# A change to a kernel

A Trainium2 kernel in Tile for eight cores. Each change is traced through the code before it is run; then its result is given, and at the end why.

## The inputs

From the reference program:

~~~python
D_MODEL = 1024
BATCH = 1
SEQ = 512
DEPTH = 2
GRID_W = 64
N_FOURIER_GROUPS = 4
FOURIER_GROUP_DIM = 128
D_FOURIER = N_FOURIER_GROUPS * FOURIER_GROUP_DIM
N_Q_HEADS = 8
N_KV_HEADS = 2
HEAD_DIM = 64
D_ATTN = N_Q_HEADS * HEAD_DIM
D_KV = N_KV_HEADS * HEAD_DIM
ROPE_AXIS_DIM = HEAD_DIM // 2
ROPE_THETA = 10000.0
Q_BLOCK = 128
D_GATE = D_MODEL
SPLITS = [D_FOURIER,
          D_FOURIER + D_ATTN,
          D_FOURIER + D_ATTN + D_KV,
          D_FOURIER + D_ATTN + 2 * D_KV,
          D_FOURIER + D_ATTN + 2 * D_KV + D_GATE]
D_IN_PROJ = D_FOURIER + D_ATTN + 2 * D_KV + 2 * D_GATE
PEER_HEADS = 8
PEER_N_KEYS = 128
PEER_N_EXPERTS = PEER_N_KEYS * PEER_N_KEYS
PEER_TOPK = 16
PEER_QUERY_DIM = 256
PEER_HALF = PEER_QUERY_DIM // 2
PEER_TOKEN_BLOCK = 128
DEEPNORM_ALPHA = (2.0 * DEPTH) ** 0.25
DEEPNORM_BETA = (8.0 * DEPTH) ** -0.25
LN_EPS = 1e-5
RMS_EPS = 1e-6
kernel_name = "hybrid_fnet_gqa_peer_deepnorm_encoder"
_drawn_inputs = setup_float32
def setup_float32(seed: int = 0) -> dict:
    key = jax.random.key(0)
    ks = jax.random.split(key, 20)
    nrm = jax.random.normal
    f32 = jnp.float32
    x = nrm(ks[0], (BATCH, SEQ, D_MODEL), f32)
    ln0_g = 1.0 + 0.02 * nrm(ks[1], (D_MODEL,), f32)
    ln0_b = 0.02 * nrm(ks[2], (D_MODEL,), f32)
    w_in = nrm(ks[3], (DEPTH, D_MODEL, D_IN_PROJ), f32) * D_MODEL ** -0.5
    b_gate = 0.01 * nrm(ks[4], (DEPTH, 2, D_MODEL), f32)
    q_norm_g = 1.0 + 0.02 * nrm(ks[5], (DEPTH, HEAD_DIM), f32)
    k_norm_g = 1.0 + 0.02 * nrm(ks[6], (DEPTH, HEAD_DIM), f32)
    w_branch_fourier = nrm(ks[7], (DEPTH, D_FOURIER, D_MODEL), f32) * D_FOURIER ** -0.5
    w_branch_attn = nrm(ks[8], (DEPTH, D_ATTN, D_MODEL), f32) * D_ATTN ** -0.5
    w_out = nrm(ks[9], (DEPTH, D_MODEL, D_MODEL), f32) * (DEEPNORM_BETA * D_MODEL ** -0.5)
    ln1_g = 1.0 + 0.02 * nrm(ks[10], (DEPTH, D_MODEL), f32)
    ln1_b = 0.02 * nrm(ks[11], (DEPTH, D_MODEL), f32)
    peer_w_query = nrm(ks[12], (DEPTH, D_MODEL, PEER_HEADS * PEER_QUERY_DIM), f32) * D_MODEL ** -0.5
    peer_sub_keys = nrm(ks[13], (DEPTH, PEER_HEADS, 2, PEER_N_KEYS, PEER_HALF), f32) * PEER_HALF ** -0.5
    peer_u = nrm(ks[14], (DEPTH, PEER_N_EXPERTS, D_MODEL), f32) * D_MODEL ** -0.5
    peer_v = nrm(ks[15], (DEPTH, PEER_N_EXPERTS, D_MODEL), f32) * (DEEPNORM_BETA * PEER_HEADS ** -0.5)
    ln2_g = 1.0 + 0.02 * nrm(ks[16], (DEPTH, D_MODEL), f32)
    ln2_b = 0.02 * nrm(ks[17], (DEPTH, D_MODEL), f32)
    return {"x": x, "ln0_g": ln0_g, "ln0_b": ln0_b, "w_in": w_in, "b_gate": b_gate,
            "q_norm_g": q_norm_g, "k_norm_g": k_norm_g,
            "w_branch_fourier": w_branch_fourier, "w_branch_attn": w_branch_attn,
            "w_out": w_out, "ln1_g": ln1_g, "ln1_b": ln1_b,
            "peer_w_query": peer_w_query, "peer_sub_keys": peer_sub_keys,
            "peer_u": peer_u, "peer_v": peer_v, "ln2_g": ln2_g, "ln2_b": ln2_b}
def setup_float32(seed=0):
    import zlib
    import numpy as np
    out = dict(_drawn_inputs(seed))
    spreads = {}
    factors = {'b_gate': 8.0, 'q_norm_g': 8.0, 'k_norm_g': 8.0}
    for name, (base, spread) in spreads.items():
        noise = np.random.default_rng([zlib.crc32(name.encode()), seed]).standard_normal(out[name].shape)
        drawn = base * np.exp(spread * noise) if base else spread * noise
        out[name] = __import__('jax').numpy.asarray(drawn.astype(out[name].dtype))
    for name, factor in factors.items():
        out[name] = (out[name] * factor).astype(out[name].dtype)
    return out
def setup_inputs():
    return {k: jnp.asarray(v).astype(jnp.bfloat16) for k, v in setup_float32(0).items()}
~~~

## The kernel

This version passes the check below. Parts that the changes do not touch are left out, as marked.

~~~python
import numpy as np
import ml_dtypes
from concourse import mybir
import concourse.bass as bass
F32 = mybir.dt.float32
BF = mybir.dt.bfloat16
I32 = mybir.dt.int32
ACT = mybir.ActivationFunctionType
ALU = mybir.AluOpType
AX = mybir.AxisListType
GROUPS = [list(range(8))]
ALPHA = float((2.0 * 2) ** 0.25)
SHARD = ("core_a", "core_b", "hbm")
def input_shard_spec():
    return {
        "x": (None, SHARD, None),
        "peer_u": (None, SHARD, None),
        "peer_v": (None, SHARD, None),
    }
def _tables():
    s = np.arange(512)
    ang = 2 * np.pi * ((s[:, None] * s[None, :]) % 512) / 512
# ... lines 23 to 33 left out
    col = np.tile(np.arange(64, dtype=np.float32), 8)
# ... lines 35 to 39 left out
    sgn = np.tile(np.concatenate([-np.ones(16), np.ones(16)]), 2)[None]
    rope = np.stack([cos, sin * sgn], axis=1)
    rope = rope.reshape(512, 128)
    return (seq.astype(ml_dtypes.bfloat16), fd.astype(ml_dtypes.bfloat16), rope.astype(np.float32))
def kernel(tc, ins, outs):
    nc = tc.nc
    V, A, P, T = nc.vector, nc.scalar, nc.gpsimd, nc.tensor
# ... lines 47 to 50 left out
    ident_d = nc.inline_tensor(np.eye(128, dtype=ml_dtypes.bfloat16), name="identm")
    pid = nc.sync.partition_id()
    LG = "gelu_and_others"
    L6 = "natural_log_exp_and_others"
    import contextlib
    with contextlib.ExitStack() as st:
        cst = st.enter_context(tc.sbuf_pool(name="cst", bufs=1))
        grp = st.enter_context(tc.sbuf_pool(name="grp", bufs=4))
        wp = st.enter_context(tc.sbuf_pool(name="wp", bufs=1))
        wtp = st.enter_context(tc.sbuf_pool(name="wtp", bufs=1))
        big = st.enter_context(tc.sbuf_pool(name="big", bufs=2))
        ust = st.enter_context(tc.sbuf_pool(name="ust", bufs=2))
        vst = st.enter_context(tc.sbuf_pool(name="vst", bufs=2))
        oha = st.enter_context(tc.sbuf_pool(name="oha", bufs=2))
        ap_ = st.enter_context(tc.sbuf_pool(name="act", bufs=1))
        a2 = st.enter_context(tc.sbuf_pool(name="act2", bufs=2))
        a4 = st.enter_context(tc.sbuf_pool(name="act4", bufs=4))
        acc = st.enter_context(tc.psum_pool(name="acc", bufs=4))
        gps = st.enter_context(tc.psum_pool(name="gps", bufs=2))
        tpp = st.enter_context(tc.psum_pool(name="tpp", bufs=2))
        def PA(name, dt=F32, n=512):
            return acc.tile([128, n], dt, name=name, tag="acc")
        def PG(name, dt=F32, n=512):
            return gps.tile([128, n], dt, name=name, tag="gps")
        def PT(name, dt=BF, n=1024):
            return tpp.tile([128, n], dt, name=name, tag="tp")
        def after(dma, inst):
            tc.add_manual_dep(dma.ins, inst.ins.name, mybir.DependencyInfo(mybir.DependencyClass.Sync, mybir.DependencyReason.DATA), reason="load behind a send")
        st.enter_context(tc.manual_schedule(engines={mybir.EngineType.PE, mybir.EngineType.Activation, mybir.EngineType.DVE, mybir.EngineType.SP}))
        x_sb = vst.tile([64, 1024], BF, name="x_sb", tag="vs")
        nc.sync.dma_start(out=x_sb[:], in_=ins["x"][0])
        ident = cst.tile([128, 128], BF, name="ident")
        A.dma_start(out=ident[:], in_=ident_d[:])
        A.preload_act_table_set(L6)
        prm0_raw = cst.tile([16, 128], BF, name="prm0_raw")
        nc.sync.dma_start(out=prm0_raw[0:8, :], in_=ins["ln0_g"].rearrange("(a p) -> a p", p=128))
        P.dma_start(out=prm0_raw[8:16, :], in_=ins["ln0_b"].rearrange("(a p) -> a p", p=128))
        prm_raw = cst.tile([64, 128], BF, name="prm_raw")
        for i, n in enumerate(("ln1_g", "ln1_b", "ln2_g", "ln2_b")):
            P.dma_start(out=prm_raw[i * 16:i * 16 + 16, :], in_=ins[n].rearrange("l (a p) -> (l a) p", p=128))
        bg_raw = cst.tile([4, 128], BF, name="bg_raw")
        gqk = cst.tile([128, 2, 2, 64], BF, name="gqk")
        for l in range(2):
            P.dma_start(out=gqk[:, l, 0, :], in_=ins["q_norm_g"][l:l + 1, :].to_broadcast([128, 64]))
            P.dma_start(out=gqk[:, l, 1, :], in_=ins["k_norm_g"][l:l + 1, :].to_broadcast([128, 64]))
        wsrc = ins["w_in"]
        def load_wqk(l, dep=None):
            w = wsrc[l]
            wqk = wp.tile([128, 8, 640], BF, name="wqk")
            d = nc.sync.dma_start(out=wqk[:], in_=w[:, 512:1152].rearrange("(k p) c -> p k c", p=128))
            if dep is not None:
                after(d, dep)
            return wqk
        def load_front(l):
            w = wsrc[l]
            wf = wp.tile([128, 8, 128], BF, name="wf")
            nc.sync.dma_start(out=wf[:], in_=w[:, bass.ds(128 * (pid // 2), 128)].rearrange("(k p) c -> p k c", p=128))
            wv = wp.tile([128, 8, 64], BF, name="wv")
            nc.sync.dma_start(out=wv[:], in_=w[:, bass.ds(1152 + 64 * (pid // 4), 64)].rearrange("(k p) c -> p k c", p=128))
            return wv, wf
        def load_gates(l, dep=None):
            w = wsrc[l]
            wg = oha.tile([128, 8, 2, 128], BF, name="wg", tag="gsd")
            for g in range(2):
                d = nc.sync.dma_start(out=wg[:, :, g, :], in_=w[:, bass.ds(1280 + 1024 * g + 128 * pid, 128)].rearrange("(k p) c -> p k c", p=128))
                if dep is not None:
                    after(d, dep)
            return wg
        def load_mid(l, dep=None, between=None):
            wbo = big.tile([128, 16, 1024], BF, name="wbo", tag="big")
            wb = wbo[:, 0:8]
            wo = wbo[:, 8:16]
            for d in (nc.sync.dma_start(out=wb[0:64], in_=ins["w_branch_fourier"][l].rearrange("(r p) c -> p r c", p=64)),
                      nc.sync.dma_start(out=wb[64:128], in_=ins["w_branch_attn"][l].rearrange("(r p) c -> p r c", p=64))):
                if dep is not None:
                    after(d, dep)
            if between is not None:
                between()
            nc.sync.dma_start(out=wo, in_=ins["w_out"][l].rearrange("(k p) c -> p k c", p=128))
            return wb, wo
        wqk = load_wqk(0)
        fd_t = cst.tile([128, 128], BF, name="fd_t")
        rope_t = cst.tile([128, 2, 64], F32, name="rope_t")
        for h in range(2):
            nc.sync.dma_start(out=rope_t[h * 64:h * 64 + 64], in_=rope_d[bass.ds(64 * pid, 64), :].rearrange("p (a c) -> p a c", a=2))
        front = load_front(0)
        nc.sync.dma_start(out=fd_t[:], in_=fd_d[:, bass.ds(128 * (pid % 2), 128)])
        for l in range(2):
            nc.sync.dma_start(out=bg_raw[2 * l:2 * l + 2, :], in_=ins["b_gate"][l, :, bass.ds(128 * pid, 128)])
        def load_seq(dep=None):
            t = vst.tile([128, 4, 2, 512], BF, name="seq", tag="vs")
            d = nc.sync.dma_start(out=t[:], in_=seq_d[:].rearrange("p (a b c) -> p a b c", a=4, b=2))
            if dep is not None:
                after(d, dep)
            return t
        ones = cst.tile([128, 128], BF, name="ones")
        V.memset(ones[:], 1.0 / 1024.0)
        eps_ln = cst.tile([128, 1], F32, name="eps_ln")
        V.memset(eps_ln[:], 1e-5)
        eps_rms = cst.tile([128, 1], F32, name="eps_rms")
        V.memset(eps_rms[:], 1e-6)
        one_t = cst.tile([128, 1], F32, name="one_t")
        V.memset(one_t[:], 1.0)
        itr = cst.tile([128, 128, 8], BF, name="itr")
        P.iota(itr[:], pattern=[[1, 128], [0, 8]], base=0, channel_multiplier=0, allow_small_or_imprecise_dtypes=True)
        iti = cst.tile([128, 4, 128], I32, name="iti")
        P.iota(iti[:], pattern=[[0, 4], [1, 128]], base=0, channel_multiplier=0)
        prm0_ps = PT("prm0_ps")
        T.transpose(prm0_ps[:, :16], prm0_raw[:], ident[:16, :16])
        prm = cst.tile([128, 80], F32, name="prm")
        V.tensor_copy(prm[:, 0:16], prm0_ps[:, :16])
        nbg = cst.tile([128, 4], F32, name="nbg")
        def bc(col):
            return prm[:, col * 8:col * 8 + 8].unsqueeze(2).to_broadcast([128, 8, 64])
        def load_peer(l, dep=None):
            wq = wp.tile([128, 8, 256], BF, name="wq")
            d1 = nc.sync.dma_start(out=wq[:], in_=ins["peer_w_query"][l][:, bass.ds(256 * pid, 256)].rearrange("(k p) c -> p k c", p=128))
            kraw = wp.tile([128, 2, 128], BF, name="kraw")
            d2 = nc.sync.dma_start(out=kraw[:], in_=ins["peer_sub_keys"][l, bass.ds(pid, 1)].rearrange("h s k j -> k (h s) j"))
            if dep is not None:
                after(d1, dep)
                after(d2, dep)
            return wq, kraw
        def u_loader(l):
            uT = big.tile([128, 16, 8, 128], BF, name="uT", tag="big")
            src = ins["peer_u"][l].rearrange("(j p) d -> p j d", p=128)
            raw = {}
            def load(j2):
                raw[j2] = ust.tile([128, 2, 1024], BF, name="ur")
                nc.sync.dma_start(out=raw[j2][:], in_=src[:, 2 * j2:2 * j2 + 2, :])
            def steps(j0, j1, act=False):
                for j2 in range(j0, j1):
                    ur = raw.pop(j2)
                    for jj in range(2):
                        j = 2 * j2 + jj
                        pu = PT("pu")
                        for dt in range(8):
                            T.transpose(pu[:, dt * 128:dt * 128 + 128], ur[:, jj, dt * 128:dt * 128 + 128], ident[:])
                        if j % 2 == 1 or act:
                            A.copy(uT[:, j].rearrange("p a b -> p (a b)"), pu[:])
                        else:
                            V.tensor_copy(uT[:, j].rearrange("p a b -> p (a b)"), pu[:])
                    if j2 + 2 < 8:
                        load(j2 + 2)
            steps.load = load
            return uT, steps
        def load_v(l, d2, dep=None):
            v = vst.tile([128, 16, 256], BF, name="v", tag="vs")
            d = nc.sync.dma_start(out=v[:], in_=ins["peer_v"][l].rearrange("(j p) d -> p j d", p=128)[:, :, d2 * 256:d2 * 256 + 256])
            if dep is not None:
                after(d, dep)
            return v
        def rope_tables(l):
            E = V if l == 0 else P
            gc = ap_.tile([128, 5, 64], F32, name="gc")
            gs = ap_.tile([128, 5, 64], F32, name="gs")
            for ps_, h0, n, q in ((slice(0, 64), 0, 5, 0), (slice(64, 128), 0, 3, 0), (slice(64, 128), 3, 2, 1)):
                hs = slice(h0, h0 + n)
                E.tensor_tensor(gc[ps_, hs, :], rope_t[ps_, 0].unsqueeze(1).to_broadcast([64, n, 64]),
                                gqk[ps_, l, q, :].unsqueeze(1).to_broadcast([64, n, 64]), op=ALU.mult)
                for a in range(2):
                    for h in range(2):
                        o0 = a * 32 + h * 16
                        s0 = a * 32 + (1 - h) * 16
                        E.tensor_tensor(gs[ps_, hs, o0:o0 + 16], rope_t[ps_, 1, o0:o0 + 16].unsqueeze(1).to_broadcast([64, n, 16]),
                                        gqk[ps_, l, q, s0:s0 + 16].unsqueeze(1).to_broadcast([64, n, 16]), op=ALU.mult)
            return gc, gs
        def residual_ln(xres, o, gcol, split, full=True):
            z = ap_.tile([128, 8, 64], F32, name="z")
            zb = ap_.tile([128, 8, 64], BF, name="zb")
            sq = ap_.tile([128, 8, 64], BF, name="sq")
# ... lines 222 to 235 left out
            musq = ap_.tile([128, 64], F32, name="musq")
            A.activation(musq[:], mom[:, 0:64], ACT.Square)
            rs = ap_.tile([128, 64], F32, name="rs")
            zc = ap_.tile([128, 8, 64], F32, name="zc", tag="zc")
            x32 = a2.tile([128, 8, 64], F32, name="x32")
            xhi = a2.tile([128, 8, 64], BF, name="xhi")
            xlo = ap_.tile([128, 8, 64], BF, name="xlo") if split else None
            hs = (slice(0, 4), slice(4, 8))
            def pb(col, s):
                return prm[:, col * 8 + s.start:col * 8 + s.stop].unsqueeze(2).to_broadcast([128, 4, 64])
            V.tensor_tensor(zc[:, 0:4], z[:, 0:4], mom[:, 0:64].unsqueeze(1).to_broadcast([128, 4, 64]), op=ALU.subtract)
# ... lines 247 to 266 left out
        def allgather_x(xo, stream):
            xa = ap_.tile([128, 8, 8, 64], BF, name="xa")
            with tc.collective(replica_groups=GROUPS, shared_outs=[xa[:]], sems=1, stream=stream) as cc:
                inc = cc.remote_dma_broadcast_einops(xa[:].rearrange("p r k t -> p r (k t)"), xo[:].rearrange("p k t -> p (k t)"),
                                                     remote_sem=cc.sems[0], repeat="R p f -> S p R f")
                cc.wait_inc(cc.sems[0], inc, acquire=[xa[:]])
            return xa, cc.last_trigger
        px = PT("px")
# ... lines 275 to 281 left out
        uT, u_steps = u_loader(0)
        for l in range(2):
# ... lines 284 to 296 left out
            sqq = ap_.tile([128, 5, 64], F32, name="sqq", tag="zc")
            A.activation(sqq[:], pq3, ACT.Square)
            ra = oha.tile([128, 5, 64], F32, name="ra", tag="ohA")
            rb = oha.tile([128, 10, 2, 16], F32, name="rb", tag="ohB")
# ... lines 301 to 303 left out
            ss = ap_.tile([128, 5], F32, name="ss")
# ... lines 305 to 310 left out
            rr = oha.tile([128, 5, 64], F32, name="rr", tag="ohB")
            V.tensor_tensor(rr[:], ra[:], ss[:].unsqueeze(2).to_broadcast([128, 5, 64]), op=ALU.mult)
            hl = ap_.tile([128, 5, 2, 64], BF, name="hl")
            A.copy(hl[:, :, 0, :], rr[:])
            V.tensor_tensor(hl[:, :, 1, :], rr[:], hl[:, :, 0, :], op=ALU.subtract)
            vsb = ap_.tile([128, 4, 64], BF, name="vsb")
# ... lines 317 to 322 left out
            ycat = ap_.tile([128, 512], BF, name="ycat")
# ... lines 324 to 326 left out
            xf = ap_.tile([128, 512], BF, name="xf")
# ... lines 328 to 330 left out
            for h in range(8):
                b0 = 0 if h < 5 else 64
                T.transpose((pqT if h < 5 else pkT)[:, h * 64:h * 64 + 64], hl[b0:b0 + 64, h % 5].rearrange("p a c -> p (a c)"), ident[b0:b0 + 64, b0:b0 + 64])
            for i in range(4):
                for u in range(2):
                    T.transpose(pkT[u * 64:u * 64 + 64, 512 + i * 64:576 + i * 64], hl[64:128, 3 + i // 2, i % 2], ident[64:128, 64:128])
            sqk = oha.tile([128, 8, 3, 64], BF, name="sqk", tag="gsd")
            A.copy(sqk[:, 0:5, 0, :], pqT[:, 0:320].rearrange("p (s t) -> p s t", s=5))
            A.copy(sqk[:, 5:8, 0, :], pkT[:, 320:512].rearrange("p (s t) -> p s t", s=3))
            for kh in range(2):
                V.tensor_copy(sqk[:, 4 * kh:4 * kh + 4, 1:3, :], pkT[:, 512 + 128 * kh:640 + 128 * kh].rearrange("p (g t) -> p g t", g=2).unsqueeze(1).to_broadcast([128, 4, 2, 64]))
            rqk = grp.tile([128, 3, 8, 64], BF, name="rqk", tag="grt")
            with tc.collective(replica_groups=GROUPS, shared_outs=[rqk[:]], sems=1, stream="q") as cc:
                inc = cc.remote_dma_broadcast_einops(rqk[:], sqk[:], remote_sem=cc.sems[0], rearrange="R p S g t -> S p g R t")
                cc.wait_inc(cc.sems[0], inc, acquire=[rqk[:]])
            t_q = cc.last_trigger
            if l == 0:
                wb, wo = load_mid(0, t_q)
                wq, kraw = load_peer(0)
                u_steps.load(0)
                u_steps.load(1)
            else:
                wb, wo = mid1
            ge = grp.tile([128, 2, 512], F32, name="ge", tag="grt")
            gate = oha.tile([128, 2, 512], BF, name="gate", tag="ohA")
            def gate_mm(g):
                pg = PA("pg")
                for dt in range(8):
                    T.matmul(pg[:], wg[:, dt, g, :], xa[:, :, dt, :], start=(dt == 0), stop=(dt == 7))
                A.activation(ge[:, g, :], pg[:], ACT.Exp, bias=nbg[:, 2 * l + g:2 * l + g + 1], scale=-1.0)
# ... lines 361 to 365 left out
            for tt in range(4):
                T.matmul(pz[:, tt * 128:tt * 128 + 128], xf[:, tt * 128:tt * 128 + 128], fd_t[:], start=True, stop=True)
            zf = ap_.tile([128, 4, 128], BF, name="zf")
            A.copy(zf[:].rearrange("p a b -> p (a b)"), pz[:])
            gate_mm(0)
            pT = grp.tile([128, 4, 4, 128], BF, name="pT", tag="grt")
            sc = [None] * 4
            prs = [None] * 4
            def score(qt):
                psc = PA("psc")
                for g in range(2):
                    T.matmul(psc[:], rqk[:, 0, 2 * qt:2 * qt + 2, :].rearrange("p a b -> p (a b)"), rqk[:, 1 + g].rearrange("p a b -> p (a b)"), start=(g == 0), stop=(g == 1))
                sc[qt] = psc
            def smax(qt):
                nb = a2.tile([128, 1], F32, name="nb")
                V.tensor_reduce(nb[:], sc[qt][:], axis=AX.X, op=ALU.max, negate=True)
                pr = a4.tile([128, 512], BF, name="pr")
                rsum = a4.tile([128, 1], F32, name="rsum")
                A.activation(pr[:], sc[qt][:], ACT.Exp, bias=nb[:], accum_out=rsum[:])
                prs[qt] = (pr, rsum)
            def norm(qt):
                pr, rsum = prs[qt]
                V.reciprocal(rsum[:], rsum[:])
                V.tensor_scalar(pr[:], pr[:], rsum[:], None, op0=ALU.mult)
                pp = PG("pp", BF, 1024)
                for s4 in range(4):
                    T.transpose(pp[:, s4 * 128:s4 * 128 + 128], pr[:, s4 * 128:s4 * 128 + 128], ident[:])
                return pp
            def unload(qt, pp, act=False):
                (A.copy if act else V.tensor_copy)(pT[:, :, qt, :], pp[:, :512].rearrange("p (a b) -> p a b", a=4))
            for qt in range(4):
                score(qt)
# ... lines 398 to 404 left out
            for tt in range(4):
                for h in range(2):
                    T.matmul(pyf[:64, :], zf[:, tt, h * 64:h * 64 + 64], seq_t[:, tt, h, :], start=(tt == 0 and h == 0), stop=(tt == 3 and h == 1))
            unload(0, p0)
            p2 = norm(2)
            unload(1, p1, True)
            p3 = norm(3)
            A.copy(ycat[0:64, :], pyf[:64, :])
            unload(2, p2)
            unload(3, p3)
            gate_mm(1)
            pya = PA("pya")
            for s4 in range(4):
                T.matmul(pya[64:128, :], vsb[:, s4, :], pT[:, s4].rearrange("p a b -> p (a b)"), start=(s4 == 0), stop=(s4 == 3))
            A.copy(ycat[64:128, 0:256], pya[64:128, 0:256])
            V.tensor_copy(ycat[64:128, 256:512], pya[64:128, 256:512])
            yr = ap_.tile([128, 8, 64], BF, name="yr")
            with tc.collective(replica_groups=GROUPS, shared_outs=[yr[:]], sems=1, stream="y") as cc:
                inc = cc.remote_dma_broadcast_einops(yr[:], ycat[:].rearrange("p (s t) -> p s t", s=8), remote_sem=cc.sems[0], rearrange="R p S t -> S p R t")
                cc.wait_inc(cc.sems[0], inc, acquire=[yr[:]])
            V.tensor_scalar(ge[:], ge[:], 3.0e38, None, op0=ALU.min)
            for g in range(2):
                A.activation(ge[:, g, :], ge[:, g, :], ACT.Ln, bias=one_t[:])
                A.activation(gate[:, g, :], ge[:, g, :], ACT.Exp, scale=-1.0)
            gr = oha.tile([128, 8, 2, 64], BF, name="gr", tag="ohB")
            with tc.collective(replica_groups=GROUPS, shared_outs=[gr[:]], sems=1, stream="gate") as cc:
                inc = cc.remote_dma_broadcast_einops(gr[:], gate[:], remote_sem=cc.sems[0], rearrange="R p g (S t) -> S p R g t")
                cc.wait_inc(cc.sems[0], inc, acquire=[gr[:]])
            if l == 1:
                u_steps(5, 6)
            pbf = PA("pbf").__getitem__(slice(None)).rearrange("p (a b) -> p a b", a=8)
            pba = PA("pba").__getitem__(slice(None)).rearrange("p (a b) -> p a b", a=8)
            for dt in range(8):
                for r in range(8):
                    T.matmul(pbf[:, dt, :], wb[0:64, r, dt * 128:dt * 128 + 128], yr[0:64, r, :], start=(r == 0), stop=(r == 7))
                    T.matmul(pba[:, dt, :], wb[64:128, r, dt * 128:dt * 128 + 128], yr[64:128, r, :], start=(r == 0), stop=(r == 7))
            if l == 0:
                u_steps(0, 1)
            m1 = ap_.tile([128, 8, 64], BF, name="m1", tag="xf")
            m2 = ap_.tile([128, 8, 64], BF, name="m2", tag="zf")
            mx = ap_.tile([128, 8, 64], BF, name="mx", tag="xlo")
# ... lines 446 to 451 left out
            for dt in range(8):
                for k in range(8):
                    T.matmul(po[:, dt, :], wo[:, k, dt * 128:dt * 128 + 128], mx[:, k, :], start=(k == 0), stop=(k == 7))
            x1f, x1, _ = residual_ln(x32, po, 2 + l, False)
            tc.keep_in_program_order(A.preload_act_table_set(LG))
            xa1, t_x1 = allgather_x(x1, "x")
            kT = ap_.tile([128, 2, 128], BF, name="kT")
            pk = PT("pk")
            for i in range(2):
                T.transpose(pk[:, i * 128:i * 128 + 128], kraw[:, i, :], ident[:])
            V.tensor_copy(kT[:].rearrange("p a b -> p (a b)"), pk[:, :256])
            u_steps(*((1, 5) if l == 0 else (6, 8)))
            qT = ap_.tile([128, 2, 512], BF, name="qT", tag="z")
            for i in range(2):
                pqq = PA("pqq")
                for k in range(8):
                    T.matmul(pqq[:], wq[:, k, i * 128:i * 128 + 128], xa1[:, :, k, :], start=(k == 0), stop=(k == 7))
                if i == 0:
                    A.copy(qT[:, i, :], pqq[:])
                else:
                    V.tensor_copy(qT[:, i, :], pqq[:])
            s1 = grp.tile([128, 8, 128], F32, name="s1", tag="grt")
            s2 = grp.tile([128, 8, 128], F32, name="s2", tag="grt")
            for b in range(2):
                pss = PG("pss").__getitem__(slice(None)).rearrange("p (a b) -> p a b", a=4)
                for i in range(4):
                    tt = b * 2 + i // 2
                    T.matmul(pss[:, i, :], qT[:, i % 2, tt * 128:tt * 128 + 128], kT[:, i % 2, :], start=True, stop=True)
                V.scalar_tensor_tensor(s1[:, b * 4:b * 4 + 4].rearrange("p a b -> p (a b)").bitcast(I32), pss.rearrange("p a b -> p (a b)").bitcast(I32), -128,
                                       iti[:].rearrange("p a b -> p (a b)"), op0=ALU.bitwise_and, op1=ALU.bitwise_or)
            wt = wtp.tile([128, 16, 512], BF, name="wt")
            def u_mm(j0, j1):
                for j in range(j0, j1):
                    pu_ = PA("pact")
                    for dt in range(8):
                        T.matmul(pu_[:], uT[:, j, dt, :], xa1[:, :, dt, :], start=(dt == 0), stop=(dt == 7))
                    A.activation(wt[:, j, :], pu_[:], ACT.Gelu)
            if l == 1:
                vts = [load_v(l, 0, t_x1), load_v(l, 1, t_x1)]
            if l == 0:
                u_mm(0, 2)
                u_steps(5, 6, True)
                u_mm(2, 3)
                u_steps(6, 7, True)
                u_mm(3, 4)
                u_steps(7, 8, True)
                u_mm(4, 6)
                wqk = load_wqk(1, t_x1)
                front = load_front(1)
                mid1 = load_mid(1)
                vts = [load_v(l, 0), load_v(l, 1)]
                u0, (uT, u_steps) = uT, u_loader(1)
                u_steps.load(0)
                u_steps.load(1)
                uT1, uT = uT, u0
                wq, kraw = load_peer(1)
            else:
                u_mm(0, 6)
            tv = ap_.tile([128, 8, 16], F32, name="tv")
            for h4 in (range(0, 4), range(4, 8)):
                for i in h4:
                    V.max(tv[:, i, 0:8], s1[:, i, :])
                for i in h4:
                    V.match_replace(s2[:, i, :], tv[:, i, 0:8], s1[:, i, :], -3.0e38)
                for i in h4:
                    V.max(tv[:, i, 8:16], s2[:, i, :])
            ix = ap_.tile([128, 8, 16], I32, name="ix")
            tv_r, tv = tv, ap_.tile([128, 8, 16], F32, name="tvd")
            V.scalar_tensor_tensor(tv[:], tv_r[:], 0.0078125, tv_r[:, :, 0:1].to_broadcast([128, 8, 16]), op0=ALU.subtract, op1=ALU.subtract)
            V.tensor_scalar(ix[:], tv_r[:].bitcast(I32), 127, None, op0=ALU.bitwise_and)
            ixs = ap_.tile([128, 4, 16], I32, name="ixs")
            tv4 = tv[:].rearrange("p (h s) k -> p h s k", s=2)
            ix4 = ix[:].rearrange("p (h s) k -> p h s k", s=2)
            V.tensor_scalar(ixs[:], ix4[:, :, 0, :], 7, None, op0=ALU.logical_shift_left)
            NC_ = 54
            cv = ap_.tile([128, 4, NC_], F32, name="cv")
            ci = ap_.tile([128, 4, NC_], I32, name="ci")
            o = 0
            for (a0, na, nb_) in ((0, 1, 16), (1, 1, 8), (2, 2, 5), (4, 4, 3), (8, 8, 1)):
                n = na * nb_
                for h in range(4) if na > 1 and nb_ > 1 else (None,):
                    if h is None:
                        if na == 1:
                            i0v = tv4[:, :, 0, a0:a0 + 1].to_broadcast([128, 4, nb_])
# ... lines 536 to 557 left out
            t16 = ap_.tile([128, 4, 16], F32, name="t16")
            cv2 = ap_.tile([128, 4, NC_], F32, name="cv2", tag="ci")
# ... lines 560 to 565 left out
            ge16 = ap_.tile([128, 4, 16], F32, name="ge16")
            gsum = ap_.tile([128, 4], F32, name="gsum")
            th = ap_.tile([128, 4, 16], F32, name="th")
# ... lines 569 to 575 left out
            pay = ap_.tile([128, 4, 3, 16], BF, name="pay")
            i12 = ap_.tile([128, 2, 64], I32, name="i12")
# ... lines 578 to 586 left out
            psd = ap_.tile([48, 8, 64], BF, name="psd")
            V.tensor_copy(psd[:].rearrange("p s t -> p (s t)"), ppay[:48, :512])
            payT = ap_.tile([128, 3, 64], BF, name="payT")
            with tc.collective(replica_groups=GROUPS, shared_outs=[payT[:]], sems=1, stream="q") as cc:
                inc = cc.remote_dma_broadcast_einops(payT[:], psd[:], remote_sem=cc.sems[0], rearrange="R (q k) S t -> S (R k) q t", sizes={"k": 16})
                cc.wait_inc(cc.sems[0], inc, acquire=[payT[:]])
            grs = []
            wv_ = wt[:].rearrange("p j (r c t) -> p j r c t", r=8, c=4)
            def g_mult(c, jh):
                js = slice(jh * 8, jh * 8 + 8)
                V.tensor_tensor(wv_[:, js, :, c, :], wv_[:, js, :, c, :], grs[c][:, :, js, :].rearrange("p r j t -> p j r t"), op=ALU.mult)
            JS = ((8, 9), (9, 10), (10, 11), (11, 11), (11, 12), (12, 13), (13, 13), (13, 14))
            for c in range(4):
                gsd = oha.tile([128, 128, 16], BF, name="gsd", tag="gsd")
                for e in range(2):
                    ohA = oha.tile([128, 128, 8], BF, name="ohA", tag="ohA")
                    ohB = oha.tile([128, 128, 8], BF, name="ohB", tag="ohB")
                    cs = slice(c * 16 + e * 8, c * 16 + e * 8 + 8)
                    V.tensor_tensor(ohB[:], itr[:], payT[:, 1, cs].unsqueeze(1).to_broadcast([128, 128, 8]), op=ALU.is_equal)
                    V.tensor_tensor(ohA[:], itr[:], payT[:, 0, cs].unsqueeze(1).to_broadcast([128, 128, 8]), op=ALU.is_equal)
                    V.tensor_tensor(ohA[:], ohA[:], payT[:, 2, cs].unsqueeze(1).to_broadcast([128, 128, 8]), op=ALU.mult)
                    u_mm(*JS[c * 2 + e])
                    for b in range(2):
                        pgm = PG("pgm")[:].rearrange("p (a b) -> p a b", a=4)
                        for i in range(4):
                            t = b * 4 + i
                            T.matmul(pgm[:, i, :], ohB[:, :, t], ohA[:, :, t], start=True, stop=True)
                        A.copy(gsd[:, :, e * 8 + b * 4:e * 8 + b * 4 + 4], pgm.rearrange("p a b -> p b a"))
                grt = grp.tile([128, 8, 16, 16], BF, name="grt", tag="grt")
                with tc.collective(replica_groups=GROUPS, shared_outs=[grt[:]], sems=1, stream="G%d" % (c % 2)) as cc:
                    inc = cc.remote_dma_broadcast_einops(grt[:].rearrange("p r j t -> p r (j t)"), gsd[:].rearrange("p (s j) t -> p s (j t)", s=8),
                                                         remote_sem=cc.sems[0], rearrange="R p S f -> S p R f")
                    cc.wait_inc(cc.sems[0], inc, acquire=[grt[:]])
                grs.append(grt)
                if c >= 2:
                    g_mult(c - 2, 0)
            u_mm(14, 16)
            tc.keep_in_program_order(A.preload_act_table_set(L6))
            if l == 0:
                uT = uT1
                u_steps(0, 2, True)
                wg = load_gates(1)
                gc, gs = rope_tables(1)
            g_mult(2, 0)
            g_mult(3, 0)
            for c in range(4):
                g_mult(c, 1)
            ys = ap_.tile([128, 8, 64], BF, name="ys")
            for d2 in range(4):
                vt = vts[d2]
                yp = a2.tile([128, 2, 512], BF, name="yp")
                for i in range(2):
                    dt = d2 * 2 + i
                    pv = PA("pv")
# ... lines 641 to 643 left out
                if d2 < 2:
                    vts.append(load_v(l, d2 + 2))
                elif d2 == 3 and l == 0:
                    seq_t = load_seq()
                with tc.collective(replica_groups=GROUPS, shared_outs=[ys[:]], shared_ins=[yp[:]], sems=1, stream="rs%d" % (d2 % 2)) as cc:
                    inc = cc.remote_dma_broadcast_einops(ys[:, 2 * d2:2 * d2 + 2, :], yp[:], remote_sem=cc.sems[0], reduce="R p c (S t) -> S p c t", op=ALU.add)
                    cc.wait_inc(cc.sems[0], inc, acquire=[ys[:]], acquire_for_writing=[yp[:]])
            if l == 0:
                u_steps(2, 5)
            x32, xhi, xlo = residual_ln(x1f, ys, 6 + l, l == 0, False)
        pout = PT("pout")
        for dt in range(8):
            T.transpose(pout[:64, dt * 128:dt * 128 + 128], xhi[:, dt, :], ident[:])
        fo = oha.tile([64, 1024], BF, name="fo", tag="gsd")
        V.tensor_copy(fo[:], pout[:64, :])
        fa = big.tile([64, 8, 1024], BF, name="fa", tag="big")
        with tc.collective(replica_groups=GROUPS, shared_outs=[fa[:]], sems=1) as cc:
            inc = cc.remote_dma_broadcast_einops(fa[:], fo[:], remote_sem=cc.sems[0], repeat="R p f -> S p R f")
            cc.wait_inc(cc.sems[0], inc, acquire=[fa[:]])
        nc.sync.dma_start(out=outs[0][0].rearrange("(r p) d -> p r d", p=64), in_=fa[:])
~~~

## The check

Each version is built for the chip and then run in the instruction-level simulator with its race detector on. The run must end, and the outputs must be finite and agree with the reference within bounds. A version can fail by a data race, a semaphore race, a deadlock, NaN or inf, wrong values, a read of memory that it has not written, or a refusal by the build. The simulator fills memory that was never written with NaN and refuses most reads of bytes that still belong to an earlier tile. Tile gives a tile its slot at its first write; tiles of one tag take their slots in the order in which the code first writes them, while other ready work may be reordered; a deadlock over slots is found when the kernel is built. The race detector takes semaphore waits and drains, with what follows from them, as order. Queue order serves between TensorE's matmuls and transposes, except in the row-tile case below; on another engine it does not order a compute instruction's write after an earlier compute instruction's read, whatever the distance. It also counts as data races, when nothing orders them, two engines on one PSUM bank and 32-partition quadrant, reads included; two matmuls from different row tiles of one tiling mode into one bank and quadrant; and two Pool instructions in which different Q7 cores both read or both write the same 16 partitions, the cores being counted from each operand's start partition. A wait on an engine's compute instruction covers its earlier compute instructions. Most reads of SBUF or PSUM bytes last written under another tensor's name are refused, padding included.

## Change 1, to the kernel above

~~~diff
--- before.py
+++ after.py
@@ -59,7 +59,7 @@
         wp = st.enter_context(tc.sbuf_pool(name="wp", bufs=1))
         wtp = st.enter_context(tc.sbuf_pool(name="wtp", bufs=1))
         big = st.enter_context(tc.sbuf_pool(name="big", bufs=2))
-        ust = st.enter_context(tc.sbuf_pool(name="ust", bufs=2))
+        ust = st.enter_context(tc.sbuf_pool(name="ust", bufs=3))
         vst = st.enter_context(tc.sbuf_pool(name="vst", bufs=2))
         oha = st.enter_context(tc.sbuf_pool(name="oha", bufs=2))
         ap_ = st.enter_context(tc.sbuf_pool(name="act", bufs=1))
@@ -84,7 +84,7 @@
         A.preload_act_table_set(L6)
         prm0_raw = cst.tile([16, 128], BF, name="prm0_raw")
         nc.sync.dma_start(out=prm0_raw[0:8, :], in_=ins["ln0_g"].rearrange("(a p) -> a p", p=128))
-        P.dma_start(out=prm0_raw[8:16, :], in_=ins["ln0_b"].rearrange("(a p) -> a p", p=128))
+        nc.sync.dma_start(out=prm0_raw[8:16, :], in_=ins["ln0_b"].rearrange("(a p) -> a p", p=128))
         prm_raw = cst.tile([64, 128], BF, name="prm_raw")
         for i, n in enumerate(("ln1_g", "ln1_b", "ln2_g", "ln2_b")):
             P.dma_start(out=prm_raw[i * 16:i * 16 + 16, :], in_=ins[n].rearrange("l (a p) -> (l a) p", p=128))
@@ -116,18 +116,19 @@
                 if dep is not None:
                     after(d, dep)
             return wg
-        def load_mid(l, dep=None, between=None):
+        def mid_loader(l):
             wbo = big.tile([128, 16, 1024], BF, name="wbo", tag="big")
-            wb = wbo[:, 0:8]
-            wo = wbo[:, 8:16]
-            for d in (nc.sync.dma_start(out=wb[0:64], in_=ins["w_branch_fourier"][l].rearrange("(r p) c -> p r c", p=64)),
-                      nc.sync.dma_start(out=wb[64:128], in_=ins["w_branch_attn"][l].rearrange("(r p) c -> p r c", p=64))):
+            wb, wo = wbo[:, 0:8], wbo[:, 8:16]
+            def branch_weights(dep=None):
+                for d in (nc.sync.dma_start(out=wb[0:64], in_=ins["w_branch_fourier"][l].rearrange("(r p) c -> p r c", p=64)),
+                          nc.sync.dma_start(out=wb[64:128], in_=ins["w_branch_attn"][l].rearrange("(r p) c -> p r c", p=64))):
+                    if dep is not None:
+                        after(d, dep)
+            def out_weights(k0, k1, dep=None):
+                d = nc.sync.dma_start(out=wo[:, k0:k1], in_=ins["w_out"][l].rearrange("(k p) c -> p k c", p=128)[:, k0:k1])
                 if dep is not None:
                     after(d, dep)
-            if between is not None:
-                between()
-            nc.sync.dma_start(out=wo, in_=ins["w_out"][l].rearrange("(k p) c -> p k c", p=128))
-            return wb, wo
+            return wb, wo, branch_weights, out_weights
         wqk = load_wqk(0)
         fd_t = cst.tile([128, 128], BF, name="fd_t")
         rope_t = cst.tile([128, 2, 64], F32, name="rope_t")
@@ -175,10 +176,12 @@
             uT = big.tile([128, 16, 8, 128], BF, name="uT", tag="big")
             src = ins["peer_u"][l].rearrange("(j p) d -> p j d", p=128)
             raw = {}
-            def load(j2):
+            def load(j2, dep=None):
                 raw[j2] = ust.tile([128, 2, 1024], BF, name="ur")
-                nc.sync.dma_start(out=raw[j2][:], in_=src[:, 2 * j2:2 * j2 + 2, :])
-            def steps(j0, j1, act=False):
+                d = nc.sync.dma_start(out=raw[j2][:], in_=src[:, 2 * j2:2 * j2 + 2, :])
+                if dep is not None:
+                    after(d, dep)
+            def steps(j0, j1, act=False, ahead=True):
                 for j2 in range(j0, j1):
                     ur = raw.pop(j2)
                     for jj in range(2):
@@ -190,8 +193,8 @@
                             A.copy(uT[:, j].rearrange("p a b -> p (a b)"), pu[:])
                         else:
                             V.tensor_copy(uT[:, j].rearrange("p a b -> p (a b)"), pu[:])
-                    if j2 + 2 < 8:
-                        load(j2 + 2)
+                    if ahead and j2 + 3 < 8:
+                        load(j2 + 3)
             steps.load = load
             return uT, steps
         def load_v(l, d2, dep=None):
@@ -345,12 +348,11 @@
                 cc.wait_inc(cc.sems[0], inc, acquire=[rqk[:]])
             t_q = cc.last_trigger
             if l == 0:
-                wb, wo = load_mid(0, t_q)
-                wq, kraw = load_peer(0)
-                u_steps.load(0)
-                u_steps.load(1)
+                wb, wo, load_wb, load_wo = mid_loader(0)
+                load_wb(t_q)
+                load_wo(0, 4)
             else:
-                wb, wo = mid1
+                wb, wo = mid1[0:2]
             ge = grp.tile([128, 2, 512], F32, name="ge", tag="grt")
             gate = oha.tile([128, 2, 512], BF, name="gate", tag="ohA")
             def gate_mm(g):
@@ -422,6 +424,11 @@
             with tc.collective(replica_groups=GROUPS, shared_outs=[yr[:]], sems=1, stream="y") as cc:
                 inc = cc.remote_dma_broadcast_einops(yr[:], ycat[:].rearrange("p (s t) -> p s t", s=8), remote_sem=cc.sems[0], rearrange="R p S t -> S p R t")
                 cc.wait_inc(cc.sems[0], inc, acquire=[yr[:]])
+            if l == 0:
+                load_wo(4, 8, cc.last_trigger)
+                wq, kraw = load_peer(0)
+                for j in range(3):
+                    u_steps.load(j)
             V.tensor_scalar(ge[:], ge[:], 3.0e38, None, op0=ALU.min)
             for g in range(2):
                 A.activation(ge[:, g, :], ge[:, g, :], ACT.Ln, bias=one_t[:])
@@ -460,7 +467,12 @@
             for i in range(2):
                 T.transpose(pk[:, i * 128:i * 128 + 128], kraw[:, i, :], ident[:])
             V.tensor_copy(kT[:].rearrange("p a b -> p (a b)"), pk[:, :256])
-            u_steps(*((1, 5) if l == 0 else (6, 8)))
+            if l == 0:
+                u_steps(1, 3, False, False)
+                u_steps.load(4, t_x1)
+                u_steps.load(5)
+            else:
+                u_steps(6, 8)
             qT = ap_.tile([128, 2, 512], BF, name="qT", tag="z")
             for i in range(2):
                 pqq = PA("pqq")
@@ -489,22 +501,13 @@
             if l == 1:
                 vts = [load_v(l, 0, t_x1), load_v(l, 1, t_x1)]
             if l == 0:
-                u_mm(0, 2)
-                u_steps(5, 6, True)
-                u_mm(2, 3)
-                u_steps(6, 7, True)
-                u_mm(3, 4)
-                u_steps(7, 8, True)
-                u_mm(4, 6)
-                wqk = load_wqk(1, t_x1)
+                for j in range(5):
+                    u_mm(j, j + 1)
+                    u_steps(3 + j, 4 + j, j > 1)
+                u_mm(5, 6)
+                wqk = load_wqk(1)
                 front = load_front(1)
-                mid1 = load_mid(1)
                 vts = [load_v(l, 0), load_v(l, 1)]
-                u0, (uT, u_steps) = uT, u_loader(1)
-                u_steps.load(0)
-                u_steps.load(1)
-                uT1, uT = uT, u0
-                wq, kraw = load_peer(1)
             else:
                 u_mm(0, 6)
             tv = ap_.tile([128, 8, 16], F32, name="tv")
@@ -620,11 +623,19 @@
                 grs.append(grt)
                 if c >= 2:
                     g_mult(c - 2, 0)
+                if l == 0 and c == 0:
+                    mid1 = mid_loader(1)
+                    uT1, u_steps = u_loader(1)
+                    for j in range(3):
+                        u_steps.load(j, cc.last_trigger)
+                    mid1[2]()
             u_mm(14, 16)
             tc.keep_in_program_order(A.preload_act_table_set(L6))
             if l == 0:
                 uT = uT1
                 u_steps(0, 2, True)
+                mid1[3](0, 8, cc.last_trigger)
+                wq, kraw = load_peer(1)
                 wg = load_gates(1)
                 gc, gs = rope_tables(1)
             g_mult(2, 0)
~~~

### Trace

**Step 1, the hunks.**
- `ust` goes from 2 to 3 buffers: one more slot of tag `ur`, a `[128, 2, 1024]` BF tile.
- The `ln0_b` load into `prm0_raw[8:16, :]` moves from the Pool queue to SP.
- `load_mid` becomes `mid_loader`, with closures `branch_weights` and `out_weights(k0, k1, dep)` writing parts of `wbo` (tag `big`).
- `load(j2, dep)` takes a dependency; `steps` gains `ahead` and loads `j2 + 3`.
- Layer 0 after `t_q`: branch weights and `wo[:, 0:4]` only. Layer 1 takes `mid1[0:2]`.
- After the `y` collective in layer 0: `wo[:, 4:8]`, `load_peer(0)` and `ur` loads 0 to 2.
- After `kT`: `u_steps(1, 3, False, False)`, then loads 4 and 5.
- The Gelu section: five pairs of `u_mm` and `u_steps`; the loads of layer 1 are partly removed.
- After chunk 0: `mid_loader(1)`, `u_loader(1)`, three loads and the branch weights.
- After `u_mm(14, 16)`: `mid1[3](0, 8, ...)` and `load_peer(1)`.

**Step 2, space for the third `ur` slot.** One `ur` takes 2 x 1024 x 2 = 4096 bytes per partition. Does SBUF hold 4096 more? The pools are added in bytes, with tiles rounded up to 32 bytes and each tag at its largest tile.

`cst`: `ident`, `prm0_raw`, `prm_raw`, `bg_raw`, `fd_t` and `ones` are 256 each, 1536. `gqk` 512 and `rope_t` 512. Three small constants are 96. `itr` 2048, `iti` 2048, `prm` 320, `nbg` 32. Total 7104.

`grp`: tag `grt` is 4096 (8 x 16 x 16 x 2), four slots: 16384.

`wp`: `wqk` 10240, `wf` 2048, `wv` 1024, `wq` 4096, `kraw` 512: 17920.

`wtp`: 16 x 512 x 2 = 16384.

`big`: `wbo` and `uT` are both 32768, two slots: 65536.

`vst`: `v` and `seq` are 8192, two slots: 16384.

`oha`: `gsd` 4096, `ohA` 2048, `ohB` 2048, two slots each: 16384.

**Step 3, the remaining pools.** `act`, one slot per tag:
- `gc` and `gs` 2560, `z` (shared with `qT`) 2048, `zb` and `sq` 2048, `musq` and `rs` 512, `zc` 2048, `xlo` 1024, `xa` 8192: running 18432.
- `ss` 32, `hl` 1280, `vsb` 512, `ycat` 1024, `xf` 1024, `zf` 1024, `yr` 1024, `kT` 512: running 24864.
- `tv`, `ix` and `tvd` 1536, `ixs` 256, `cv` 864, `ci` 864, `t16`, `ge16` and `th` 768, `gsum` 32: running 29184.
- `pay` 384, `i12` 512, `psd` 1024, `payT` 384, `ys` 1024: 32512.

`act2`: `x32` 2048, `xhi` 1024, `nb` 32, `yp` 2048, doubled: 10304. `act4`: `pr` 1024 and `rsum` 32, four times: 4224.

Without `ust`: 7104 + 16384 + 17920 + 16384 + 65536 + 16384 + 16384 + 32512 + 10304 + 4224 = 203136.

With two `ur` slots (8192) the passing kernel needs 211328. With three (12288) the changed one needs 215424.

**Step 4, the limit.** On the Trainium skill's SBUF page a trn2 partition has 224 KiB active, less 16 KiB reserved for DMA descriptors, about 208 KiB, or 212992 bytes. The passing kernel's 211328 fits with 1664 to spare, which agrees with its passing. The changed kernel's 215424 is 2432 over.

Does anything shrink? No hunk removes a tile, shortens one or merges a tag: `wbo`, `wq` and `kraw` keep their shapes, and moving a load in time does not alter a pool's reservation. All SBUF pools are entered on one `ExitStack` and stay open together, so none reuses another's bytes. Removing the rounding saves well under 500 bytes. Tiles in omitted lines could only add to the total. The page writes the limit with an approximation sign, so the exact reserve carries some doubt.

**Step 5, `ur` trips in layer 0.** Are all eight loaded before being popped? Loads 0, 1, 2 follow `y`. `u_steps(0, 1)` pops 0 and loads 3. `u_steps(1, 3, False, False)` pops 1 and 2 without loading; explicit loads bring 4 and 5. In the five-trip loop, `j = 0` pops 3 and loads 6, `j = 1` pops 4 and loads 7, and `j = 4` pops 7. At most three are live. `u_mm(j, j + 1)` reads blocks 0 to 4, while blocks 0 to 5 exist after step 2. This closes.

**Step 6, layer 1 and the rebinding.** `uT1, u_steps = u_loader(1)` leaves `uT` on layer 0, so `u_mm(14, 16)` still reads the old table until `uT = uT1`. Loads 0 to 2 occur at chunk 0; `u_steps(0, 2, True)` adds 3 and 4; `u_steps(2, 5)` adds 5, 6 and 7; `u_steps(5, 6)` and `u_steps(6, 8)` drain them.

**Step 7, slots of `big`.** First writes run: `wbo` of layer 0, `uT` of layer 0, `wbo` of layer 1 (`mid1[2]()`), `uT1` (`u_steps(0, 2, True)`), `fa`. The third needs the old `wbo`, whose last reader is the `po` matmul before. The fourth needs the old `uT`, last read by `u_mm(14, 16)`, earlier in PE order. No cycle appears.

**Step 8, dependencies and bytes.** Could an SP load behind a trigger block that trigger? The `y` trigger needs `ycat`, whose visible inputs were loaded earlier on SP. The chunk-0 trigger needs `gsd`, which needs none of the layer 1 loads behind it. `wo` is written as `0:4` plus `4:8` in layer 0 and `0:8` in layer 1, before the `po` loop reads `wo[:, k]`. `wq` and `kraw` are loaded before their readers in each layer. `prm0_raw[8:16, :]` has the same bytes and is an ordinary SP load, which the skill allows. No fault follows here.

**Step 9, weighing.** Order, slots and indices hold as traced. The one fault is the third `ur` buffer: 4096 bytes against 1664 spare. It would be met while memory is assigned, before any simulation and on every schedule. The forecast is a refusal for lack of SBUF space; the remaining doubt is the exact size of the reserve.

Verdict before the run: the build refuses it (chance of passing: 22 in 100).

### Result

The version was refused by the build.

~~~text
ValueError: Not enough space for pool "act4" with 4.125 kb per partition, max_allocated=0 in MemoryType.SB. There was 1.59375 kb per partition left
Pool allocated at kernel.py:75
~~~

## Trying a fix

Steps 2 to 4 found this. The message's 4.125 kb is the 4224 bytes of `act4`; 1.59375 kb is 1632, so 2592 are missing. Sharing three dead slots of `act` supplies 1024 + 1024 + 864 = 2912 and keeps the third `ur` buffer.

~~~diff
--- before.py
+++ after.py
@@ -528,5 +528,5 @@
             V.tensor_scalar(ixs[:], ix4[:, :, 0, :], 7, None, op0=ALU.logical_shift_left)
             NC_ = 54
-            cv = ap_.tile([128, 4, NC_], F32, name="cv")
+            cv = ap_.tile([128, 4, NC_], F32, name="cv", tag="hl")
             ci = ap_.tile([128, 4, NC_], I32, name="ci")
             o = 0
@@ -588,5 +588,5 @@
                 T.transpose(ppay[:48, tt * 128:tt * 128 + 128], pay[:, tt].rearrange("p q k -> p (q k)"), ident[:])
             u_mm(6, 8)
-            psd = ap_.tile([48, 8, 64], BF, name="psd")
+            psd = ap_.tile([48, 8, 64], BF, name="psd", tag="ycat")
             V.tensor_copy(psd[:].rearrange("p s t -> p (s t)"), ppay[:48, :512])
             payT = ap_.tile([128, 3, 64], BF, name="payT")
@@ -643,5 +643,5 @@
             for c in range(4):
                 g_mult(c, 1)
-            ys = ap_.tile([128, 8, 64], BF, name="ys")
+            ys = ap_.tile([128, 8, 64], BF, name="ys", tag="yr")
             for d2 in range(4):
                 vt = vts[d2]
~~~

`act4` then fits with 320 bytes spare. `hl`, `ycat` and `yr` have their last visible uses before `cv`, `psd` and `ys` are first written, and the reverse holds at layer 1, so the slots should alternate without a cycle. The risks are a use in a left-out line, the two collective buffers `yr` and `ys` in one slot, and a fault in the changed load order that the refusal hid. Chance of passing: 77 in 100.

The patched version passed the check.

The run confirms that the three shared slots free enough SBUF and that the changed load order passes with three `ur` buffers; it was not run on a chip. The patch cures the shortage and keeps the whole change. It gives up separate slots: `cv`, `psd` and `ys` now wait for the last uses of `hl`, `ycat` and `yr`, and at layer 1 the reverse. That no left-out line uses these tiles later was a guess, and the run found no fault in it. No run tested one sharing alone, but the smallest, 864 bytes, exceeds the spare 320, so the space needs all three. Another place to save is `iti`, which holds four equal rows of 128.

## Why change 1 failed

All SBUF pools stay open together on one `ExitStack`, and each reserves its buffers times the largest tile of each tag. The rule comes from the code and the message, and the Trainium skill's SBUF page gives the usable size. The pool named is the last SBUF pool entered; the growth is in `ust`. With two `ur` slots the same count leaves 1504 bytes after the last pool, and that margin protected the kernel before the change.

On a chip. The build refuses this version, so no program exists and nothing reaches a chip.

The trace in hindsight. The forecast was right; Steps 2 to 4 decided it by the real cause. The listed tiles recount to 203136 bytes without `ust`.

Step 4, "2432 over": the message gives 2592. Its "1664 to spare" is 1504 by the same count. The 160 bytes between are either tiles on left-out lines or a slightly smaller limit; no printed line says which. Step 9 repeats "1664 spare".

Step 8, "whose visible inputs were loaded earlier on SP": `ident`, used in `norm` on the way to `ycat`, is loaded by `A.dma_start`.

The result settles that the change does not fit, but not the exact size of the reserve. The orders and slots of Steps 5 to 8 were not run in the refused version; the patched version kept those lines and passed, so the refusal hid no second fault that the check finds.

To carry over. When a change adds a buffer to a pool in a kernel whose SBUF is nearly full, add up every pool's reservation in bytes, bufs times each tag's largest tile, and compare the growth with the spare; the pool named in the message need not be the one that grew.
